# A change to a kernel

A Trainium2 kernel in raw Bass. Each change is traced through the code before it is run; then its result is given, and at the end why.

## The inputs

From the reference program:

~~~python
D_MODEL = 1024
BATCH = 1
SEQ = 512
DEPTH = 1
N_Q_HEADS = 8
N_KV_HEADS = 2
Q_PER_KV = N_Q_HEADS // N_KV_HEADS
HEAD_DIM = D_MODEL // 16
WINDOW = 128
BLOCK = 128
BRANCH_WIDTH = D_MODEL // 2
KV_WIDTH = N_KV_HEADS * HEAD_DIM
LRU_BLOCKS = 8
LRU_BLOCK_DIM = BRANCH_WIDTH // LRU_BLOCKS
CONV_WIDTH = 4
CONV_PAD = (2, 1)
LRU_C = 8.0
SSM_GROUP = 16
SSM_GROUPS = BRANCH_WIDTH // SSM_GROUP
SSM_STATE = 64
N_BRANCH = 3
IN_COLS = BRANCH_WIDTH + 2 * KV_WIDTH + 3 * BRANCH_WIDTH + N_BRANCH * D_MODEL
N_GROUPS = 4
EXPERTS_PER_GROUP = 4
TOP_K = 2
D_EXPERT = D_MODEL // 4
NORM_EPS = 1e-6
MASK_VALUE = -1e30
kernel_name = 'hybrid_gated_swa_rglru_s5_hmoe'
~~~

The reference program's inputs, by name, type and shape:

~~~text
x: float32 [1, 512, 1024]
norm1_g: float32 [1, 1024]
w_in: float32 [1, 1024, 5376]
attn_sink: float32 [1, 8]
lru_conv_w: float32 [1, 4, 512]
lru_conv_b: float32 [1, 512]
lru_w_r: float32 [1, 2, 8, 64, 64]
lru_b_r: float32 [1, 2, 512]
lru_w_i: float32 [1, 2, 8, 64, 64]
lru_b_i: float32 [1, 2, 512]
lru_lambda: float32 [1, 2, 512]
ssm_a_re: float32 [1, 2, 32, 64]
ssm_a_im: float32 [1, 2, 32, 64]
ssm_log_step: float32 [1, 2, 32]
ssm_b_re: float32 [1, 2, 32, 64, 16]
ssm_b_im: float32 [1, 2, 32, 64, 16]
ssm_c_re: float32 [1, 32, 16, 64]
ssm_c_im: float32 [1, 32, 16, 64]
ssm_d: float32 [1, 512]
ssm_w_glu: float32 [1, 512, 1024]
ssm_b_glu: float32 [1, 1024]
w_branch: float32 [1, 3, 512, 1024]
w_out: float32 [1, 1024, 1024]
norm2_g: float32 [1, 1024]
moe_w_group: float32 [1, 1024, 4]
moe_b_group: float32 [1, 4]
moe_w_expert: float32 [1, 1024, 16]
moe_b_expert: float32 [1, 16]
moe_w1: float32 [1, 4, 4, 1024, 256]
moe_w3: float32 [1, 4, 4, 1024, 256]
moe_w2: float32 [1, 4, 4, 256, 1024]
final_norm_g: float32 [1024]
~~~

## The kernel

This version passes the check below. Parts that the changes do not touch are left out, as marked.

~~~python
import numpy as np
import concourse.bass as bass
from concourse import mybir
from contextlib import ExitStack
T, D = 512, 1024
P = 128
NT, KT = T // P, D // P
NQ, NKV, HD = 8, 2, 64
GQ = NQ // NKV
BW = D // 2
CT = BW // P
NBR = 3
# ... lines 13 to 16 left out
CONV = 4
LB = 64
LRU_C = 8.0
G, C, N = 32, 16, 64
L = 8
NC = T // L
GP = G // 2
E, FE, NGRP = 16, 256, 4
SLAB = 2048
# ... lines 26 to 35 left out
def constants():
# ... lines 37 to 45 left out
    c[:, K_DLT:K_DLT + C] = (p[:, None] % C) == np.arange(C)[None, :]
# ... lines 47 to 49 left out
class Ring:
    def __init__(self, size):
        self.size, self.jobs = size, []
    def add(self, key, by):
        self.jobs.append((key, by))
    def index(self, key):
        return next(n for n, (k, _) in enumerate(self.jobs) if k == key)
    def emptied(self, n):
        by = self.jobs[n][1]
        return by, sum(1 for _, b in self.jobs[:n + 1] if b == by)
def key_blocks(nb):
    lo, hi = max(0, nb - 1), min(NT - 1, nb + 1)
    return lo, hi - lo + 1
SSM_STEPS = {
    (0, 1): [("K", 0)], (0, 2): [("M", 0)], (0, 3): [("K", 1)], (0, 4): [("M", 1), ("Y1", 0)], (0, 5): [("Y2", 0)],
    (0, 6): [("Y3", 0)], (0, 7): [("K", 2), ("Y1", 1)],
# ... lines 66 to 78 stand in the diff
    return order + [("g", b, d) for b in (0, 2) for d in range(KT)]
def plan():
    big, tp, sc = Ring(4), Ring(2), Ring(2)
    tp.add("prm", "a")
    tp.add("s5p", "v")
    for k in range(KT):
        tp.add(("x", k), "v")
    for step, arg in EARLY:
        if step == "P":
            big.add(arg, "a")
        if step == "C":
            for r in range(2):
                tp.add(("c", r), "v")
        if step == "G":
            for w in range(2):
                for d in range(2):
                    big.add(("lru", arg, w, d), "a")
        if step == "X":
            for half in range(2):
                tp.add(("x2", arg, half), "a")
        if step == "U":
            tp.add(("U", arg), "v")
        if step == "W":
            for g4 in range(4):
                tp.add(("w", arg, g4), "a")
# ... lines 104 to 109 stand in the diff
    for d in range(KT):
        for i in range(GQ if d + 1 < KT else 0):
            sc.add(("s", d + 1, i), "v")
        for k in range(key_blocks(d // 2)[1]):
            tp.add(("p", d, k), "av"[k % 2])
        if d + 1 < KT:
            big.add(("g", 1, d + 1), "a")
        big.add(("pv", d), "v")
        big.add(("p", 1, d), "v")
    for b in (0, 2):
        for d in range(KT):
            big.add(("g", b, d), "a")
            if b == 0:
                big.add(("p", 0, d), "v")
            for step, ct in SSM_STEPS.get((b, d), []):
                if step == "K":
                    sc.add(("kf", ct), "v")
                    sc.add(("kb", ct), "v")
                if step == "Y1":
                    for h in range(2):
                        big.add(("y1", ct, h), "a")
                if step == "Y2":
                    tp.add(("y2", ct, 0), "v")
                    tp.add(("y2", ct, 1), "v")
                if step == "Y3":
                    tp.add(("y3", ct), "a")
    for n in range(CT):
        big.add(("z1", n), "a")
        big.add(("z0", n), "v")
    for d in range(KT):
        big.add(("p", 2, d), "v")
    for t in range(NT):
        for h in range(2):
            big.add(("wo", t, h), "v")
    for t in range(NT):
        for h in range(2):
            tp.add(("h2", t, h), "av"[h])
    sc.add("logits", "v")
    sc.add("rank", "v")
    return big, tp, sc
def hybrid_block(nc, x, norm1_g, w_in, attn_sink, conv_w, conv_b, w_r, b_r, w_i, b_i, lam,
# ... lines 151 to 155 left out
    MUL, ADD, SUB, MAX = ALU.mult, ALU.add, ALU.subtract, ALU.max
# ... lines 157 to 160 left out
    with ctx:
        def sb(name, shape, dt=f32):
            return ctx.enter_context(nc.sbuf_tensor(name, shape, dt))
        def sem(name):
            return ctx.enter_context(nc.semaphore(name))
# ... lines 166 to 179 left out
        with ExitStack() as early:
            hnh = early.enter_context(nc.sbuf_tensor("hnh", [P, KT, T], f32r))
            hnl = early.enter_context(nc.sbuf_tensor("hnl", [P, KT, T], f32r))
# ... lines 183 to 197 left out
        xrp = sb("xrp", [P, CT * (T + CONV - 1)])
        xc = sb("xc", [P, CT * T])
        r1 = sb("r1", [P, 6 * SLAB])
        X = sb("X", [P, 4 * GP * (NC + 1)])
        U = sb("U", [P, G * NC])
        bb = sb("bb", [P, 4, GP, C])
        cc = sb("cc", [P, 2, GP, C])
# ... lines 205 to 208 left out
        dskip = sb("dskip", [2 * C, GP])
        dd = sb("dd", [2 * C, GP, C])
        slot_i = sb("slot_i", [P, 2, NT], i32)
        idx = sb("idx", [P, IW, 2], i32)
        ntot = sb("ntot", [1, 1], i32)
        ident = cst[:, K_ID:K_ID + P]
        xt = r1[:, 0:4096].rearrange("p (t d) -> p t d", t=NT)
        xs = r1[:, 4096:8192].rearrange("p (t d) -> p t d", t=NT)
        mixed = mix[:, :].rearrange("p (k t) -> p k t", k=KT)
        oatt, olru = [act[:, i * 2048:(i + 1) * 2048].rearrange("p (c t) -> p c t", c=CT) for i in range(2)]
        ossm = U[:, :].rearrange("p (c t) -> p c t", c=CT)
        branch_in = (oatt, olru, ossm)
        uT = oatt
        xrv = xrp[:, :].rearrange("p (c t) -> p c t", c=CT)
        xcv = xc[:, :].rearrange("p (c t) -> p c t", c=CT)
        Xv = X[:, :].rearrange("p (d g s) -> p d g s", d=4, g=GP)
        Xd = X[:, :].rearrange("p (d r g s) -> p d r g s", d=2, r=2, g=GP)
        Uv = U[:, :].rearrange("p (g k) -> p g k", g=G)
        wri = mix[:, 0:1024].rearrange("p (w d c j) -> p w d c j", w=2, d=2, c=CT)
# ... lines 228 to 241 stand in the diff
        pT = r1[:, 9216:10752].rearrange("p (k q) -> p k q", k=3)
        prows = r1[0:R_END, 11264:11264 + P]
        srows = r1[0:96, 11392:11392 + P]
        lstep = r1[0:96, 11520:11522]
        s5p = r1[:, 11522:11618]
        cs = r1[:, 11618:11682].rearrange("p (i g) -> p i g", i=2)
        s5t = r1[:, 11776:12288].rearrange("p (i g) -> p i g", i=16)
        cp = r1[:, 0:4608].rearrange("p (b d g m) -> p b d g m", b=2, d=4, g=4)
        tmpC, tmpD = r1[:, 4608:5184], r1[:, 5184:5760]
        kx = r1[0:2 * C, 5760:6720].rearrange("p (g m) -> p g m", g=4)
        y1 = r1[:, 6720:7232].rearrange("p (g k) -> p g k", g=8)
        y2 = r1[0:NC, 7232:8256].rearrange("p (j g c) -> p j g c", j=L, g=8)
        mms = [(late[:, 0:1024], late[:, 1024:2048], r1[:, 8256:9280], r1[:, 9280:10304])[i]
               .rearrange("p (g m) -> p g m", g=8) for i in range(CT)]
        sct = late[:, 2048:2176].rearrange("p (i d g) -> p i d g", i=2, d=4)
        x2 = xrp[0:NC, 0:1024].rearrange("p (g j c) -> p g j c", g=8, j=L)
        gbuf = xrp[:, 0:1024].rearrange("p (b t) -> p b t", b=2)
        bbd = xrp[:, 1024:1536].rearrange("p (d g h c) -> p d g h c", d=4, g=4, h=2)
        g2b, fgb = X[:, 0:1024], X[:, 1024:2048]
        wge = X[:, 2048:2208].rearrange("p (k c) -> p k c", k=KT)
        bge = X[:, 2208:2228]
        blank = X[:, 2240:2240 + 2 * (NSLOT // P + 2)].bitcast(i32).rearrange("p (n c) -> p n c", c=2)
# ... lines 264 to 266 left out
        w13 = [r1[:, i * 2 * SLAB:(i + 1) * 2 * SLAB].rearrange("p (w k f) -> p w k f", w=2, k=KT) for i in range(2)]
        w2s = [r1[:, (4 + i) * SLAB:(5 + i) * SLAB].rearrange("p (k f) -> p k f", k=2) for i in range(2)]
# ... lines 269 to 271 left out
        yb = U[:, :].rearrange("p (b d) -> p b d", b=2)
# ... lines 273 to 281 left out
        banks = {"big": [ctx.enter_context(nc.psum_tensor(f"big{i}", [P, 512], f32)) for i in range(4)],
                 "tp": [ctx.enter_context(nc.psum_tensor(f"tp{i}", [P, 512], f32)) for i in range(2)],
                 "sc": [ctx.enter_context(nc.psum_tensor(f"sc{i}", [P, 512], f32)) for i in range(2)]}
        rings = {"big": BIG, "tp": TP, "sc": SC}
        full = {r: sem(f"{r}_full") for r in rings}
# ... lines 287 to 293 left out
        dve_step, act_step, pool_step = sem("dve_step"), sem("act_step"), sem("pool_step")
# ... lines 295 to 325 left out
        def branch_slab(slabs, b, n):
            cols = slice(n * 256, n * 256 + 256)
# ... lines 328 to 335 left out
        column = {"u": COL_U, "xr": COL_XR, "gr": COL_GR, "k": COL_K, "v": COL_V}
        for key in ORDER:
            if key[0] == "q":
                q_slab(key[1])
            elif key[0] == "g":
# ... lines 341 to 357 left out
        def index_of(slabs, key):
            return next(n for n, (k, _) in enumerate(slabs) if k == key)
# ... lines 360 to 364 left out
        def pe_bank(eng, ring, key):
            r = rings[ring]
            n = r.index(key)
            if n >= r.size:
                by, count = r.emptied(n - r.size)
                eng.wait_ge(free[ring, by], count)
            return banks[ring][n % r.size]
        def full_bank(eng, ring, key):
            r = rings[ring]
            n = r.index(key)
            eng.wait_ge(full[ring], n + 1)
            return banks[ring][n % r.size]
        def emptied(ring, key):
            by, count = rings[ring].emptied(rings[ring].index(key))
            return free[ring, by], count
# ... lines 380 to 389 left out
        def _(sp):
# ... lines 391 to 459 left out
        def _(pool):
# ... lines 461 to 477 left out
            for ct in range(CT):
# ... lines 479 to 481 left out
                for d in range(2):
                    cols = slice(d * GP + 4 * ct, d * GP + 4 * ct + 4)
                    def power(r):
                        rows = pw[:, r, L - 1::-1, cols] if d == 0 else pw[:, r, 0:L, cols]
                        return bc(rows.rearrange("p j g -> p g j"), 3, C)
# ... lines 487 to 496 left out
            pool.wait_ge(*emptied("sc", ("st", KT - 1)))
# ... lines 498 to 516 left out
            for ct in range(CT):
# ... lines 518 to 521 left out
                for d in range(2):
                    cols = slice(d * GP + 4 * ct, d * GP + 4 * ct + 4)
                    def power_up(r):
                        rows = pw[:, r, 0:L + 1, cols] if d == 0 else pw[:, r, L::-1, cols]
                        return bc(rows.rearrange("p j g -> p g j"), 3, C)
# ... lines 527 to 599 left out
        def _(pe):
            mmul = nc.tensor.matmul
            def turn(dst, src, n=P):
                return nc.tensor.transpose(dst, src, cst[0:n, K_ID:K_ID + n])
# ... lines 604 to 609 left out
            def split_weights(key):
                m = ORDER.index(key)
                pe.wait_ge(*lo_done(m))
                return [w[:, m % 2, :].rearrange("p (k c) -> p k c", k=KT) for w in (wh, wl)]
            def channels(key, w, rhs, ks):
                bank = pe_bank(pe, "big", key)
                for k in range(ks):
                    ins = mmul(bank[:, :], w[:, k, :], rhs[:, k, :], start=(k == 0), stop=(k == ks - 1))
                ins.then_inc(full["big"], 1)
            def project(key):
                w = split_weights(key)
                bank = pe_bank(pe, "big", key)
                for k in range(KT):
                    mmul(bank[:, :], w[0][:, k, :], hnh[:, k, :], start=(k == 0), stop=False)
                    mmul(bank[:, :], w[0][:, k, :], hnl[:, k, :], start=False, stop=False)
                    ins = mmul(bank[:, :], w[1][:, k, :], hnh[:, k, :], start=False, stop=(k == KT - 1))
                ins.then_inc(full["big"], 1)
            def branch(b, d):
                w = plain_weights(("p", b, d // 2)).rearrange("p (k c) -> p k c", k=CT)
                channels(("p", b, d), w[:, :, (d % 2) * P:(d % 2 + 1) * P], branch_in[b], CT)
            pe.wait_ge(cst_in, 32)
            pe.wait_ge(prow_in, 16 * 8)
            turn(pe_bank(pe, "tp", "prm")[:, 0:R_END], prows[:, :], R_END).then_inc(full["tp"], 1)
            pe.wait_ge(srow_in, 16 * 3)
            pe.wait_ge(srows_ready, 1)
            turn(pe_bank(pe, "tp", "s5p")[:, 0:96], srows[:, :], 96).then_inc(full["tp"], 1)
            pe.wait_ge(xs_ready, NT)
            for k in range(KT):
                bank = pe_bank(pe, "tp", ("x", k))
                for t in range(NT):
# ... lines 640 to 655 stand in the diff
                    bank = pe_bank(pe, "tp", ("c", r))
                    for q in range(CT):
                        ins = turn(bank[:, q * P:(q + 1) * P], crow[:, r, q].rearrange("p h n -> p (h n)"))
                    ins.then_inc(full["tp"], 1)
            def lru_gates(ct):
                if ct == 0:
                    pe.wait_ge(lru_w_in, 16 * 8)
                pe.wait_ge(conv_done, ct + 1)
                for w in range(2):
                    for d in range(2):
                        bank = pe_bank(pe, "big", ("lru", ct, w, d))
                        for h in range(2):
                            rows = slice(h * LB, (h + 1) * LB)
# ... lines 669 to 675 stand in the diff
                        ins = turn(bank[0:NC, j * P:(j + 1) * P], uT[:, ct, half * 4 + j::L])
                    ins.then_inc(full["tp"], 1)
            def turn_to_tokens(ct):
                for half in range(2):
                    pe.wait_ge(*emptied("tp", ("x2", ct, half)))
                bank = pe_bank(pe, "tp", ("U", ct))
                for g in range(8):
                    ins = turn(bank[:, g * NC:(g + 1) * NC], x2[:, g].rearrange("p j c -> p (j c)"), NC)
                ins.then_inc(full["tp"], 1)
            def turn_input_matrices(ct):
                pe.wait_ge(wn_ready, 2 * ct + 2)
                for g4 in range(4):
                    bank = pe_bank(pe, "tp", ("w", ct, g4))
                    for q in range(4):
                        ins = turn(bank[:, q * P:(q + 1) * P], wn[:, q, g4, :])
                    ins.then_inc(full["tp"], 1)
            def chunk_inputs(ct):
                pe.wait_ge(*emptied("tp", ("U", ct)))
                for d in (2 * ct, 2 * ct + 1):
                    bank = pe_bank(pe, "sc", ("st", d))
                    for h in range(2):
                        g4 = 2 * (d % 2) + h
                        pe.wait_ge(*emptied("tp", ("w", ct, g4)))
                        for q in range(4):
                            for g2 in range(2):
                                g = 4 * d + 2 * h + g2
                                rhs = Uv[:, g, :] if q < 2 else Uv[:, g, ::-1]
                                ins = mmul(bank[g2 * N:(g2 + 1) * N, (q * 2 + h) * NC:(q * 2 + h + 1) * NC],
                                           wt[:, g4, q, g2 * N:(g2 + 1) * N], rhs, start=True, stop=True)
                    ins.then_inc(full["sc"], 1)
            def scores(u):
                if u == 0:
                    pe.wait_ge(*emptied("big", ("q", CT - 1)))
                nb, h = u // 2, u % 2
                lo, n = key_blocks(nb)
                rows = slice(h * HD, (h + 1) * HD)
                for i in range(GQ):
                    bank = pe_bank(pe, "sc", ("s", u, i))
# ... lines 714 to 724 stand in the diff
                    scores(d + 1)
                nb, h = d // 2, d % 2
                lo, n = key_blocks(nb)
                pe.wait_ge(s_prob, d + 1)
                for k in range(n):
                    bank = pe_bank(pe, "tp", ("p", d, k))
                    for i in range(GQ):
                        ins = turn(bank[:, i * P:(i + 1) * P], prs[d % 2][:, i, k * P:(k + 1) * P])
                    ins.then_inc(full["tp"], 1)
                if d + 1 < KT:
                    project(("g", 1, d + 1))
                bank = pe_bank(pe, "big", ("pv", d))
                for k in range(n):
                    pe.wait_ge(*emptied("tp", ("p", d, k)))
                    ins = mmul(bank[h * HD:(h + 1) * HD, :], vS[:, lo + k, h * HD:(h + 1) * HD], pT[:, k, :],
                               start=(k == 0), stop=(k == n - 1))
# ... lines 741 to 743 left out
            def ssm_kernels(ct):
                pe.wait_ge(cp_ready, 2 * ct + 2)
                pe.wait_ge(bbd_ready, 2 * ct + 2)
                for name, d, off in (("kf", 0, 0), ("kb", 1, C)):
                    bank = pe_bank(pe, "sc", (name, ct))
                    for g4 in range(4):
                        for r in range(2):
                            ins = mmul(bank[0:2 * C, g4 * P:(g4 + 1) * P],
# ... lines 752 to 754 left out
            def ssm_products(ct):
# ... lines 756 to 758 left out
                for g in (0, 2, 4, 6, 1, 3, 5, 7):
                    if g < 2:
                        bank = pe_bank(pe, "big", ("y1", ct, g))
                    dst = bank[:, (g // 2) * NC:(g // 2 + 1) * NC]
                    rows = slice((g % 2) * N, (g % 2 + 1) * N)
                    gp = 4 * ct + g // 2
                    mmul(dst, mms[ct][:, g, :], Uv[:, 8 * ct + g, :], start=True, stop=False)
                    for q in range(4):
                        off = C if q < 2 else 0
                        st = Xv[rows, q, gp, 0:NC] if q < 2 else Xv[rows, q, gp, NC - 1::-1]
                        ins = mmul(dst, cp[rows, ct % 2, q, g // 2, off:off + P], st, start=False, stop=(q == 3))
                    if g >= 6:
                        ins.then_inc(full["big"], 1)
            def ssm_to_chunks(ct):
                pe.wait_ge(*emptied("big", ("y1", ct, 1)))
                for half in range(2):
                    bank = pe_bank(pe, "tp", ("y2", ct, half))
                    for g in range(4):
                        ins = turn(bank[0:NC, g * P:(g + 1) * P], y1[:, 4 * half + g, :])
                    ins.then_inc(full["tp"], 1)
            def ssm_to_channels(ct):
                for half in range(2):
                    pe.wait_ge(*emptied("tp", ("y2", ct, half)))
                bank = pe_bank(pe, "tp", ("y3", ct))
                for j in range(L):
                    ins = turn(bank[:, j * NC:(j + 1) * NC], y2[:, j].rearrange("p g c -> p (g c)"), NC)
                ins.then_inc(full["tp"], 1)
            steps = {"K": ssm_kernels, "Y1": ssm_products, "Y2": ssm_to_chunks, "Y3": ssm_to_channels}
            pe.wait_ge(*emptied("big", ("pv", KT - 1)))
# ... lines 788 to 795 left out
            pe.wait_ge(*emptied("tp", ("y3", CT - 1)))
# ... lines 797 to 804 left out
            def turn_h2(t):
                pe.wait_ge(h2_ready, t + 1)
                for half in range(2):
                    bank = pe_bank(pe, "tp", ("h2", t, half))
                    for k in range(4):
                        ins = turn(bank[:, k * P:(k + 1) * P], h2[:, t, (4 * half + k) * P:(4 * half + k + 1) * P])
                    ins.then_inc(full["tp"], 1)
            def logits(t):
                for half in range(2):
                    pe.wait_ge(*emptied("tp", ("h2", t, half)))
                for k in range(KT):
                    ins = mmul(lb[:, t * (NGRP + E):(t + 1) * (NGRP + E)], h2T[:, t % 2, k, :], wge[:, k, :],
                               start=(k == 0), stop=(k == KT - 1))
                ins.then_inc(full["sc"] if t == NT - 1 else logits_done, 1)
            for t in range(NT):
                for h in range(2):
                    bank = pe_bank(pe, "big", ("wo", t, h))
                    for k in range(KT):
                        w = plain_weights(("wo", h, k // 2)).rearrange("p (k c) -> p k c", k=2)
                        ins = mmul(bank[:, :], mixed[:, k, t * P:(t + 1) * P], w[:, k % 2, :],
                                   start=(k == 0), stop=(k == KT - 1))
                    ins.then_inc(full["big"], 1)
                if t == 0:
                    lb = pe_bank(pe, "sc", "logits")
# ... lines 829 to 836 left out
            rb = pe_bank(pe, "sc", "rank")
            pe.wait_ge(mask_ready, 1)
            for t in range(NT + 1):
                for i in range(min(t + 1, NT)):
                    m = K_TRI if i == t else K_ONE
                    ins = mmul(rb[:, t * E:(t + 1) * E], cst[:, m:m + P], rt[7][:, i, :],
# ... lines 843 to 846 left out
            def turn_rows(i, h, first):
# ... lines 848 to 850 left out
                for k in range(KT):
                    ins = turn(banks["tp"][k // 4][:, (k % 4) * P:(k % 4 + 1) * P], xg[:, h, k * P:(k + 1) * P])
                ins.then_inc(xg_turned, 1)
            def hidden(i, h, first):
# ... lines 855 to 858 left out
                for c in range(KC):
                    pe.wait_ge(w13_lo, i * KC + (c + 1))
                    for k in range(KC_K * c, KC_K * (c + 1)):
                        mmul(bank, xgTh[:, h, k, :], w13h[:, :, k], start=(k == 0), stop=False)
                        mmul(bank, xgTh[:, h, k, :], w13l[:, :, k], start=False, stop=False)
                        ins = mmul(bank, xgTl[:, h, k, :], w13h[:, :, k], start=False, stop=(k == KT - 1))
                    ins.then_inc(hid_full if c == KC - 1 else w13_used, 1)
            def turn_hidden(i, h, first):
# ... lines 867 to 869 left out
                for k in range(2):
                    ins = turn(banks["sc"][1][:, k * P:(k + 1) * P], hh[:, h, k * P:(k + 1) * P])
                ins.then_inc(hT_full, 1)
            def outputs(i, h, second):
# ... lines 874 to 879 left out
                for q in range(2):
                    for k in range(2):
                        ins = mmul(banks["big"][2 * h + q][:, :], hT[:, h, k, :], w[:, k, q * 512:(q + 1) * 512],
# ... lines 883 to 909 left out
        def _(act_e):
            steps = [0]
            fn = nc.scalar.activation
# ... lines 913 to 916 left out
            def emptying(ring, ins):
                ins.then_inc(free[ring, "a"], 1)
# ... lines 919 to 924 left out
            for row, rows, src in ((R_G1, KT, norm1_g.rearrange("(r p) -> r p", p=P)),
# ... lines 926 to 931 left out
                load(prows[row:row + rows, :], src).then_inc(prow_in, 16)
            load(sink, attn_sink.partition_broadcast(P)).then_inc(prow_in, 16)
            load(dskip[:, :], d_skip.rearrange("(g q) -> q g", q=2 * C), allow_slow_non_contiguous=True).then_inc(dskip_in, 16)
# ... lines 935 to 946 left out
            for t in range(NT):
                act_e.wait_ge(x_in, 16 * NT)
                fn(act[:, t * D:(t + 1) * D], xt[:, t, :], ACT.Square, accum_out=ssq[:, t:t + 1]).then_inc(squares, 1)
            act_e.wait_ge(mean_ready, 1)
            fn(rstd, ssq, ACT.Sqrt).then_inc(root_ready, 1)
            act_e.wait_ge(srow_in, 16 * 3)
            fn(lstep[64:96, :], lstep[64:96, :], ACT.Exp).then_inc(step_exp, 1)
            bank = full_bank(act_e, "tp", "prm")
            emptying("tp", fn(prm[:, :], bank[:, 0:R_END], ACT.Copy))
            act_e.wait_ge(free["tp", "a"], 1)
            def split_hi(m):
                if m < len(ORDER):
                    act_e.wait_ge(raw_in[m % WR], slab_count(raw_slabs, m, WR))
                    fn(wh[:, m % 2, :], wraw[:, m % WR, :], ACT.Copy).then_inc(hi_ready, 1)
            def projected(key, dst, f, **more):
                bank = full_bank(act_e, "big", key)
                emptying("big", fn(dst, bank[:, :], f, **more))
                split_hi(ORDER.index(key) + 2)
            for k in range(KT):
                bank = full_bank(act_e, "tp", ("x", k))
                fn(hnh[:, k, :], bank[:, :], ACT.Identity, scale=prm[:, R_G1 + k:R_G1 + k + 1]).then_inc(x_hi, 1)
                if k < 2:
                    split_hi(k)
            act_e.wait_ge(cl_arg, 1)
            fn(lt[:, 1, :], lt[:, 0, :], ACT.Exp).then_inc(cl_exp, 1)
            act_e.wait_ge(s5_arg, 1)
            fn(s5t[:, 1, :], s5t[:, 0, :], ACT.Exp).then_inc(s5_act, 1)
            act_e.wait_ge(s5_arg, 2)
            fn(cs[:, :, :], s5t[:, 2:4, :], ACT.Sin).then_inc(s5_act, 1)
            def softmax_exp(u):
                n = key_blocks(u // 2)[1]
                b = u % 2
                act_e.wait_ge(s_max, u + 1)
                for i in range(GQ):
                    fn(prs[b][:, i, 0:n * P], prs[b][:, i, 0:n * P], ACT.Exp, bias=anm[:, b, i:i + 1],
                       accum_out=asum[:, b, i:i + 1])
                fn(aes[:, b, :], aes[:, b, :], ACT.Exp).then_inc(s_exp, 1)
            def project_out(key):
# ... lines 985 to 991 stand in the diff
                    projected(key, olru[:, key[1], :], ACT.Gelu_apprx_tanh)
                elif key[0] == "u":
                    projected(key, uT[:, key[1], :], ACT.Copy)
                elif key[0] == "q":
                    projected(key, qT[:, key[1], :], ACT.Copy, scale=SCALE)
                else:
                    gate(1, 0)
            def lru_gates(ct):
                if ct:
                    act_e.wait_ge(lru_out, ct)
                else:
                    act_e.wait_ge(cl_ready, 1)
                for w, dst, row in ((0, l_r, R_BR), (1, l_i, R_BI)):
                    for d in range(2):
                        bank = full_bank(act_e, "big", ("lru", ct, w, d))
                        col = row + d * CT + ct
                        emptying("big", fn(dst[:, d, :], bank[:, :], ACT.Sigmoid, bias=prm[:, col:col + 1]))
                act_e.wait_ge(*emptied("big", ("lru", ct, 0, 1)))
                for f, dst in ((ACT.Tanh, l_v), (ACT.Exp, l_a)):
                    for d in range(2):
                        fn(dst[:, d, :], l_r[:, d, :], f, scale=cl[:, d * CT + ct:d * CT + ct + 1]).then_inc(lru_ta, 1)
            def lru_root(ct):
                act_e.wait_ge(lru_q, ct + 1)
                fn(l_q[:, :, :], l_v[:, :, :], ACT.Sqrt).then_inc(lru_s, 1)
            def chunks_out(ct):
                for half in range(2):
                    if ct:
                        act_e.wait_ge(full["tp"], TP.index(("U", ct - 1)) + 1)
                    else:
                        act_e.wait_ge(conv_done, CT)
# ... lines 1022 to 1027 stand in the diff
                for g4 in range(4):
                    bank = full_bank(act_e, "tp", ("w", ct, g4))
                    emptying("tp", fn(wt[:, g4].rearrange("p d n -> p (d n)"), bank[:, :], ACT.Copy))
            def gate(b, d):
                n = gate_n[0]
                gate_n[0] += 1
                if b == 2:
                    dst = sgate[:, d, :]
                else:
                    if n >= 2:
                        act_e.wait_ge(gate_used, n - 1)
                    dst = gbuf[:, n % 2, :]
# ... lines 1040 to 1046 stand in the diff
            for d in range(KT):
                if d + 1 < KT:
                    softmax_exp(d + 1)
                for k in range(0, key_blocks(d // 2)[1], 2):
                    if d:
                        act_e.wait_ge(full["big"], BIG.index(("pv", d - 1)) + 1)
                    bank = full_bank(act_e, "tp", ("p", d, k))
                    emptying("tp", fn(pT[:, k, :], bank[:, :], ACT.Copy))
                if d + 1 < KT:
                    gate(1, d + 1)
            def ssm_matrices(ct):
                act_e.wait_ge(kx_ready, ct + 1)
                for j in range(L):
                    for h in range(2):
                        load(mms[ct][j * C:(j + 1) * C].rearrange("p (g h) m -> p g h m", h=2)[:, :, h, :],
                             kx[h * C:(h + 1) * C, :, (L - 1 - j) * C:(L - 1 - j) * C + P]).then_inc(mm_in, 16)
            def ssm_products(ct):
                for h in range(2):
                    bank = full_bank(act_e, "big", ("y1", ct, h))
                    if ct:
                        act_e.wait_ge(full["tp"], TP.index(("y2", ct - 1, 1)) + 1)
                    emptying("big", fn(y1.rearrange("p (g h) k -> p g h k", h=2)[:, :, h, :],
                                       bank[:, 0:4 * NC].rearrange("p (g k) -> p g k", g=4), ACT.Copy))
            def ssm_to_channels(ct):
                bank = full_bank(act_e, "tp", ("y3", ct))
                emptying("tp", fn(xcv[:, ct, :].rearrange("p (k j) -> p j k", j=L),
# ... lines 1073 to 1080 left out
            for n in range(CT):
                bank = full_bank(act_e, "big", ("z1", n))
# ... lines 1083 to 1086 left out
                emptying("big", fn(gbuf[:, n % 2, :], bank[:, :], ACT.Sigmoid, bias=prm[:, R_BG + CT + n:R_BG + CT + n + 1]))
            def h2_turned(t):
                bank = full_bank(act_e, "tp", ("h2", t, 0))
                if t >= 2:
                    act_e.wait_ge(logits_done, t - 1)
                emptying("tp", fn(h2T[:, t % 2, 0:4], bank[:, :].rearrange("p (k s) -> p k s", k=4), ACT.Copy))
            act_e.wait_ge(full["big"], BIG.index(("p", 2, KT - 1)) + 1)
            for t in range(NT):
                act_e.wait_ge(*emptied("big", ("wo", t, 1)))
                fn(act[:, t * D:(t + 1) * D], xres[:, t, :], ACT.Square, accum_out=ssq2[:, t:t + 1]).then_inc(x1_sq, 1)
                act_e.wait_ge(mean_ready, 2 + t)
                fn(rstd2[:, t:t + 1], ssq2[:, t:t + 1], ACT.Sqrt).then_inc(x1_root, 1)
# ... lines 1099 to 1101 left out
            def rows_in(i, h, second):
# ... lines 1103 to 1105 left out
                for q in range(2):
                    fn(xgTh[:, h, 4 * q:4 * q + 4, :], banks["tp"][q][:, :].rearrange("p (k s) -> p k s", k=4),
                       ACT.Copy).then_inc(rows_hi, 1)
            def w13_parts(i, h, c, first=False):
# ... lines 1110 to 1117 left out
                fn(w13h[:, :, KC_K * c:KC_K * (c + 1)], w13[h][:, :, KC_K * c:KC_K * (c + 1)], ACT.Copy).then_inc(w13_hi, 1)
            def silu(i, h, second):
# ... lines 1120 to 1122 left out
                fn(sg[:, h, :], banks["sc"][0][:, 0:FE], ACT.Silu).then_inc(silu_done, 1)
            def rows_done(i, h):
                act_e.wait_ge(y_full, i + 1)
                act_e.wait_ge(rows_out[h], (i - h) * 8)
                fn(yb[:, h, 0:512], banks["big"][2 * h][:, :], ACT.Copy).then_inc(yb_a, 1)
            act_e.wait_ge(w_arg, 1)
            fn(rg[3], rg[2], ACT.Exp).then_inc(w_exp, 1)
            act_e.wait_ge(w_arg, 2)
            fn(rs[8], rs[7], ACT.Exp).then_inc(w_exp, 1)
# ... lines 1132 to 1154 left out
            for t in range(NT):
                act_e.wait_ge(acc_ready, t + 1)
                fn(act[:, t * D:(t + 1) * D], xres[:, t, :], ACT.Square, accum_out=ssq3[:, t:t + 1]).then_inc(out_sq, 1)
                act_e.wait_ge(mean_ready, 2 + NT + t)
                fn(rstd3[:, t:t + 1], ssq3[:, t:t + 1], ACT.Sqrt).then_inc(out_root, 1)
        @block.vector
        def _(dve):
# ... lines 1162 to 1167 left out
            def emptying(ring, ins):
                ins.then_inc(free[ring, "v"], 1)
# ... lines 1170 to 1177 left out
            bank = full_bank(dve, "tp", "s5p")
            emptying("tp", nc.vector.tensor_copy(s5p[:, :], bank[:, 0:96]))
            dve.wait_ge(*emptied("tp", "prm"))
            for k in range(KT):
                bank = full_bank(dve, "tp", ("x", k))
                dve.wait_ge(x_hi, k + 1)
                emptying("tp", stt(hnl[:, k, :], bank[:, :], prm[:, R_G1 + k:R_G1 + k + 1],
                                   hnh[:, k, :].bitcast(f32), MUL, SUB))
# ... lines 1186 to 1201 left out
            dve.wait_ge(*emptied("tp", "s5p"))
# ... lines 1203 to 1234 left out
            sr, si = bc(q[7], 2, C), bc(q[8], 2, C)
# ... lines 1236 to 1241 left out
            for lo, n, by in ((1, 1, 1), (1, 2, 2), (1, 4, 4)):
                xr_, xi_ = pw[:, 0, lo:lo + n, :], pw[:, 1, lo:lo + n, :]
                yr_, yi_ = bc(pw[:, 0, by, :], 1, n), bc(pw[:, 1, by, :], 1, n)
                dst = slice(lo + by, lo + by + n)
# ... lines 1246 to 1253 left out
            for d in range(2):
                cols = slice(d * GP, (d + 1) * GP)
# ... lines 1256 to 1260 left out
            tt(dd[:, :, :], bc(dskip[:, :], 2, C), bc(cst[0:2 * C, K_DLT:K_DLT + C], 1, GP), MUL).then_inc(s5_tab, 1)
            def softmax_max(u):
# ... lines 1263 to 1266 left out
                for i in range(GQ):
                    bank = full_bank(dve, "sc", ("s", u, i))
# ... lines 1269 to 1271 left out
                    emptying("sc", nc.vector.tensor_tensor_reduce(
                        out=prs[b][:, i, 0:n * P], in0=bank[:, 0:n * P], in1=btab[:, h, off:off + n * P], scale=1.0,
                        scalar=sink[:, h:h + 1], op0=ADD, op1=MAX, accum_out=am[:, b, i:i + 1]))
                dve.wait_ge(*emptied("sc", ("s", u, GQ - 1)))
# ... lines 1276 to 1286 left out
            def rest_of(key):
# ... lines 1288 to 1290 left out
                if key[0] == "xr":
                    convolve(key[1])
            def convolve(ct):
                dve.wait_ge(pad_zero, 2)
                dve.wait_ge(*emptied("big", ("xr", ct)))
# ... lines 1296 to 1300 left out
            def c_out(_):
                for r in range(2):
                    bank = full_bank(dve, "tp", ("c", r))
                    for h in range(2):
                        rows = slice(h * N, (h + 1) * N)
                        src = bank[rows, :].rearrange("p (g h c) -> p g h c", h=2, c=C)[:, :, h, :]
                        ins = nc.vector.tensor_copy(cc[rows, r], src)
                    emptying("tp", ins)
            def lru_squares(ct):
                dve.wait_ge(*emptied("big", ("lru", ct, 1, 1)))
                dve.wait_ge(conv_done, CT)
                tt(l_i[:, :, :], l_i[:, :, :], bc(xcv[:, ct, :], 1, 2), MUL)
                dve.wait_ge(lru_ta, 4 * ct + 2)
                link(ts(l_q[:, :, :], l_v[:, :, :], -1.0, 1.0, MUL, ADD))
                link(nc.vector.reciprocal(l_q[:, :, :], l_q[:, :, :]))
                stt(l_v[:, :, :], l_v[:, :, :], -2.0, l_q[:, :, :], MUL, MUL).then_inc(lru_q, 1)
            def lru_scans(ct):
                dve.wait_ge(lru_s, ct + 1)
                dve.wait_ge(lru_ta, 4 * ct + 4)
                link(tt(l_i[:, :, :], l_i[:, :, :], l_q[:, :, :], MUL))
                nc.vector.tensor_tensor_scan(l_v[:, 0, :], l_a[:, 0, :], l_i[:, 0, :], 0.0, MUL, ADD)
                link(nc.vector.tensor_tensor_scan(l_v[:, 1, ::-1], l_a[:, 1, ::-1], l_i[:, 1, ::-1], 0.0, MUL, ADD))
                link(tt(l_v[:, 0, :], l_v[:, 0, :], l_v[:, 1, :], ADD))
                dve.wait_ge(*emptied("big", ("gr", ct)))
                tt(olru[:, ct, :], olru[:, ct, :], l_v[:, 0, :], MUL).then_inc(lru_out, 1)
            def tokens_out(ct):
                bank = full_bank(dve, "tp", ("U", ct))
                emptying("tp", nc.vector.tensor_copy(Uv[:, 8 * ct:8 * ct + 8, :].rearrange("p g k -> p (g k)"), bank[:, :]))
            def chunk_inputs_out(ct):
                dve.wait_ge(x_zero, 1)
                for d in (2 * ct, 2 * ct + 1):
                    bank = full_bank(dve, "sc", ("st", d))
                    emptying("sc", nc.vector.tensor_copy(Xv[:, :, 2 * d:2 * d + 2, 1:NC + 1],
# ... lines 1334 to 1339 left out
            work = {"P": rest_of, "C": c_out, "G": lru_squares, "H": lru_scans, "U": tokens_out,
                    "S": chunk_inputs_out, "A": first_softmax}
            for step, arg in EARLY:
                if step in work:
                    work[step](arg)
            gate_n = [0]
            def gated(b, d):
                bank = full_bank(dve, "big", ("p", b, d))
                dve.wait_ge(*emptied("big", ("g", b, d)))
                g = sgate[:, d, :] if b == 2 else gbuf[:, gate_n[0] % 2, :]
                gate_n[0] += 1
                if b == 1:
                    emptying("big", tt(mixed[:, d, :], bank[:, :], g, MUL))
                    dve.wait_ge(*emptied("big", ("p", b, d)))
                    dve.nop().then_inc(gate_used, 1)
                else:
                    emptying("big", tt(g, bank[:, :], g, MUL))
                    dve.wait_ge(*emptied("big", ("p", b, d)))
                    tt(mixed[:, d, :], mixed[:, d, :], g, ADD).then_inc(gate_used, 1)
            for d in range(KT):
# ... lines 1360 to 1363 left out
                for k in range(1, key_blocks(d // 2)[1], 2):
                    if d:
                        dve.wait_ge(full["big"], BIG.index(("pv", d - 1)) + 1)
                    bank = full_bank(dve, "tp", ("p", d, k))
                    emptying("tp", nc.vector.tensor_copy(pT[:, k, :], bank[:, :]))
                if d + 1 < KT:
                    softmax_scale(d + 1)
                rows = slice((d % 2) * HD, (d % 2 + 1) * HD)
                bank = full_bank(dve, "big", ("pv", d))
                emptying("big", nc.vector.tensor_copy(oatt[rows, :, (d // 2) * P:(d // 2 + 1) * P],
                                                      bank[rows, :].rearrange("p (i q) -> p i q", i=GQ)))
                gated(1, d)
            def block_diagonal(ct):
                if ct:
                    dve.wait_ge(full["sc"], SC.index(("kb", ct - 1)) + 1)
                for h in range(2):
                    rows = slice(h * N, (h + 1) * N)
                    nc.vector.tensor_copy(bbd[rows, :, :, h, :], bb[rows, :, 4 * ct:4 * ct + 4, :]).then_inc(bbd_ready, 1)
            def lag_kernels(ct):
                kf = full_bank(dve, "sc", ("kf", ct))[0:2 * C, :].rearrange("p (g m) -> p g m", g=4)
                kb = full_bank(dve, "sc", ("kb", ct))[0:2 * C, :].rearrange("p (g m) -> p g m", g=4)
                if ct:
                    dve.wait_ge(mm_in, 16 * 2 * L * ct)
                link(nc.vector.tensor_copy(kx[:, :, (L - 1) * C:], kf))
                emptying("sc", tt(kx[:, :, (L - 1) * C:L * C], kx[:, :, (L - 1) * C:L * C], kb[:, :, (L - 1) * C:], ADD))
                emptying("sc", nc.vector.tensor_copy(kx[:, :, 0:(L - 1) * C], kb[:, :, 0:(L - 1) * C]))
                dve.wait_ge(*emptied("sc", ("kb", ct)))
                tt(kx[:, :, (L - 1) * C:L * C], kx[:, :, (L - 1) * C:L * C], dd[:, 4 * ct:4 * ct + 4, :], ADD).then_inc(kx_ready, 1)
            def ssm_to_chunks(ct):
                for half in range(2):
                    if ct and half == 0:
                        dve.wait_ge(full["tp"], TP.index(("y3", ct - 1)) + 1)
                    bank = full_bank(dve, "tp", ("y2", ct, half))
                    emptying("tp", nc.vector.tensor_copy(
                        y2[:, :, 4 * half:4 * half + 4, :].rearrange("p j g c -> p g j c"),
                        bank[0:NC, :].rearrange("p (g j c) -> p g j c", g=4, j=L)))
            link(nc.vector.memset(xrp[:, 1024:1536], 0.0))
# ... lines 1401 to 1414 left out
            for n in range(CT):
                bank = full_bank(dve, "big", ("z0", n))
                dve.wait_ge(*emptied("big", ("z1", n)))
                col = prm[:, R_BG + n:R_BG + n + 1]
                ins = stt(ossm[:, n, :], bank[:, :], col, gbuf[:, n % 2, :], ADD, MUL)
                emptying("big", ins)
                dve.wait_ge(*emptied("big", ("z0", n)))
# ... lines 1422 to 1424 left out
            def h2_turned(t):
                bank = full_bank(dve, "tp", ("h2", t, 1))
                if t >= 2:
                    dve.wait_ge(logits_done, t - 1)
                emptying("tp", nc.vector.tensor_copy(h2T[:, t % 2, 4:8], bank[:, :].rearrange("p (k s) -> p k s", k=4)))
            dve.wait_ge(x_again, 16 * NT)
            dve.wait_ge(late_in, 16 * 6)
            for t in range(NT):
                for h in range(2):
                    bank = full_bank(dve, "big", ("wo", t, h))
                    half = xres[:, t, h * 512:(h + 1) * 512]
                    emptying("big", tt(half, bank[:, :], half, ADD))
# ... lines 1437 to 1445 left out
            bank = full_bank(dve, "sc", "logits")
            emptying("sc", tt(lg, bank[:, 0:NT * (NGRP + E)].rearrange("p (t c) -> p t c", t=NT), bc(bge, 1, NT), ADD))
            dve.wait_ge(*emptied("sc", "logits"))
            lgg, lge = lg[:, :, 0:NGRP], lg[:, :, NGRP:]
            def top(mask, values, peak, score, rank, n):
                link(nc.vector.tensor_reduce(peak, values, AX.X, MAX))
                link(tt(score, values, bc(peak, 2, n), ALU.is_equal))
                link(tt(score, score, bc(cst[:, K_REV:K_REV + n], 1, NT), MUL))
                link(nc.vector.tensor_reduce(rank, score, AX.X, MAX))
# ... lines 1455 to 1467 left out
            link(nc.vector.tensor_reduce(rs[9], rg[3], AX.X, ADD))
# ... lines 1469 to 1478 left out
            dve.wait_ge(*emptied("sc", "rank"))
# ... lines 1480 to 1515 left out
                nc.vector.tensor_copy(yb[:, h, 512:1024], banks["big"][2 * h + 1][:, :]).then_inc(yb_v, 1)
# ... lines 1517 to 1566 left out
    ins, args = {}, []
# ... lines 1568 to 1575 left out
~~~

## The check

Each version is built for the chip and then run in the instruction-level simulator with its race detector on. The run must end, and the outputs must be finite and agree with the reference within bounds. A version can fail by a data race, a semaphore race, a deadlock, NaN or inf, wrong values, a read of memory that it has not written, or a refusal by the build. The simulator fills memory that was never written with NaN and refuses most reads of bytes that still belong to an earlier tile.

## Change 1, to the kernel above

~~~diff
--- before.py
+++ after.py
@@ -66,13 +66,13 @@
     (2, 0): [("M", 2), ("Y2", 1)], (2, 1): [("Y3", 1)], (2, 2): [("K", 3), ("Y1", 2)], (2, 3): [("M", 3), ("Y2", 2)],
     (2, 4): [("Y3", 2)], (2, 5): [("Y1", 3)], (2, 6): [("Y2", 3)], (2, 7): [("Y3", 3)],
 }
-EARLY = [("P", ("xr", 0)), ("P", ("xr", 1)), ("P", ("xr", 2)), ("P", ("xr", 3)), ("C", 0),
-         ("P", ("gr", 0)), ("G", 0), ("P", ("gr", 1)), ("H", 0), ("P", ("gr", 2)), ("P", ("gr", 3)),
-         ("G", 1), ("P", ("u", 0)), ("H", 1), ("P", ("u", 1)), ("P", ("u", 2)),
-         ("G", 2), ("P", ("u", 3)), ("H", 2), ("X", 0), ("P", "k"), ("U", 0), ("X", 1), ("P", "v"), ("U", 1),
-         ("G", 3), ("P", ("q", 0)), ("H", 3), ("X", 2), ("P", ("q", 1)), ("U", 2), ("X", 3), ("W", 0),
-         ("P", ("q", 2)), ("U", 3), ("S", 0), ("W", 1), ("P", ("q", 3)), ("S", 1), ("W", 2), ("A", 0),
-         ("P", ("g", 1, 0)), ("S", 2), ("W", 3), ("S", 3)]
+EARLY = [("P", ("xr", 0)), ("P", ("xr", 1)), ("P", ("xr", 2)), ("P", ("xr", 3)), ("C", 0), ("P", ("u", 0)),
+         ("G", 0), ("P", ("gr", 0)), ("H", 0), ("P", ("u", 1)), ("P", ("u", 2)),
+         ("G", 1), ("P", ("gr", 1)), ("H", 1), ("P", ("u", 3)), ("X", 0), ("W", 0), ("P", "k"), ("U", 0), ("X", 1),
+         ("G", 2), ("P", ("gr", 2)), ("H", 2), ("S", 0), ("U", 1), ("X", 2), ("P", "v"), ("W", 1), ("U", 2), ("X", 3),
+         ("P", ("gr", 3)), ("S", 1), ("U", 3), ("G", 3), ("P", ("q", 0)), ("H", 3), ("W", 2), ("V", 0),
+         ("P", ("q", 1)), ("S", 2), ("P", ("q", 2)), ("W", 3), ("P", ("q", 3)), ("S", 3), ("A", 0),
+         ("P", ("g", 1, 0))]
 def gates_order():
     order = [arg for step, arg in EARLY if step == "P"]
     order += [("g", 1, d) for d in range(1, KT)]
@@ -104,6 +104,8 @@
         if step == "S":
             for h in range(2):
                 sc.add(("st", 2 * arg + h), "v")
+        if step == "V":
+            tp.add("v", "a")
         if step == "A":
             for i in range(GQ):
                 sc.add(("s", 0, i), "v")
@@ -228,14 +230,16 @@
         btmp = mix[:, 1024:2048].rearrange("p (a g c) -> p a g c", a=2, g=2 * GP)
         bin_ = mix[:, 2048:3072].rearrange("p (r g c) -> p r g c", r=2, g=2 * GP)
         crow = mix[:, 3072:4096].rearrange("p (r t h n) -> p r t h n", r=2, t=CT, h=2)
-        l_r, l_i, l_v, l_a, l_q = [r1[:, 6144 + i * 1024:7168 + i * 1024].rearrange("p (d t) -> p d t", d=2)
-                                   for i in range(5)]
+        l_r, l_i, l_v, l_a = [r1[:, 6144 + i * 1024:7168 + i * 1024].rearrange("p (d t) -> p d t", d=2)
+                              for i in range(4)]
+        l_q = r1[:, 0:1024].rearrange("p (d t) -> p d t", d=2)
         wn = mix[:, 1024:3072].rearrange("p (d g m) -> p d g m", d=4, g=4)
         tmpA, tmpB = mix[:, 3072:3584], mix[:, 3584:4096]
         wt = late[:, 0:2048].rearrange("p (b d n) -> p b d n", b=4, d=4)
         sgate = act[:, :].rearrange("p (k t) -> p k t", k=KT)
         qT = r1[:, 0:2048].rearrange("p (a t) -> p a t", a=GQ)
         kT = r1[:, 2048:2560]
+        vT = r1[:, 10752:11264]
         vS = r1[:, 2560:3072].rearrange("p (a t) -> p a t", a=NT)
         btab = r1[:, 3072:6144].rearrange("p (h k) -> p h k", h=NQ)
         prs = [r1[:, 6144 + i * 1536:7680 + i * 1536].rearrange("p (h k) -> p h k", h=GQ) for i in range(2)]
@@ -640,16 +644,12 @@
                     ins = turn(bank[:, t * P:(t + 1) * P], xs[:, t, k * P:(k + 1) * P])
                 ins.then_inc(full["tp"], 1)
             pe.wait_ge(*emptied("tp", ("x", KT - 1)))
-            def project_v(key):
-                w = split_weights(key)
-                bank = pe_bank(pe, "big", key)
+            def turn_values(_):
+                pe.wait_ge(*emptied("big", "v"))
+                bank = pe_bank(pe, "tp", "v")
                 for t in range(NT):
-                    rows = slice(t * P, (t + 1) * P)
-                    for k in range(KT):
-                        mmul(bank[:, rows], hnh[:, k, rows], w[0][:, k, :], start=(k == 0), stop=False)
-                        mmul(bank[:, rows], hnh[:, k, rows], w[1][:, k, :], start=False, stop=False)
-                        ins = mmul(bank[:, rows], hnl[:, k, rows], w[0][:, k, :], start=False, stop=(k == KT - 1))
-                ins.then_inc(full["big"], 1)
+                    ins = turn(bank[:, t * P:(t + 1) * P], vT[:, t * P:(t + 1) * P])
+                ins.then_inc(full["tp"], 1)
             def turn_c(_):
                 pe.wait_ge(early_in, 16 * 8)
                 for r in range(2):
@@ -669,7 +669,7 @@
                             ins = mmul(bank[rows, :], wri[rows, w, d, ct, :], xcv[rows, ct, :], start=True, stop=True)
                         ins.then_inc(full["big"], 1)
             def turn_to_chunks(ct):
-                pe.wait_ge(*emptied("big", ("u", CT - 1)))
+                pe.wait_ge(*emptied("big", ("u", ct)))
                 for half in range(2):
                     bank = pe_bank(pe, "tp", ("x2", ct, half))
                     for j in range(4):
@@ -714,11 +714,9 @@
                     mmul(bank[:, 0:n * P], qT[rows, i, nb * P:(nb + 1) * P], kT[rows, lo * P:(lo + n) * P],
                          start=True, stop=True).then_inc(full["sc"], 1)
             work = {"P": project, "C": turn_c, "G": lru_gates, "X": turn_to_chunks, "U": turn_to_tokens,
-                    "W": turn_input_matrices, "S": chunk_inputs, "A": scores}
+                    "W": turn_input_matrices, "S": chunk_inputs, "V": turn_values, "A": scores}
             for step, arg in EARLY:
-                if arg == "v":
-                    project_v(arg)
-                elif step in work:
+                if step in work:
                     work[step](arg)
             for d in range(KT):
                 if d + 1 < KT:
@@ -985,7 +983,7 @@
                 if key == "k":
                     projected(key, kT, ACT.Copy)
                 elif key == "v":
-                    projected(key, vS.rearrange("p t c -> p (t c)"), ACT.Copy)
+                    projected(key, vT, ACT.Copy)
                 elif key[0] == "xr":
                     projected(key, xrv[:, key[1], 2:T + 2], ACT.Copy)
                 elif key[0] == "gr":
@@ -1022,6 +1020,9 @@
                     bank = full_bank(act_e, "tp", ("x2", ct, half))
                     emptying("tp", fn(x2[:, :, half * 4:half * 4 + 4, :].rearrange("p g j c -> p j g c"),
                                       bank[0:NC, :].rearrange("p (j g c) -> p j g c", j=4, g=8), ACT.Copy))
+            def values_out(_):
+                bank = full_bank(act_e, "tp", "v")
+                emptying("tp", fn(vS.rearrange("p t c -> p (t c)"), bank[:, :], ACT.Copy))
             def input_matrices_out(ct):
                 if ct:
                     act_e.wait_ge(full["sc"], SC.index(("st", 2 * ct - 1)) + 1)
@@ -1040,7 +1041,7 @@
                 projected(("g", b, d), dst, ACT.Sigmoid)
             gate_n = [0]
             work = {"P": project_out, "G": lru_gates, "H": lru_root, "X": chunks_out, "W": input_matrices_out,
-                    "A": softmax_exp}
+                    "V": values_out, "A": softmax_exp}
             for step, arg in EARLY:
                 if step in work:
                     work[step](arg)
~~~

### Trace

1. The hunks, in order.
 - `EARLY`: reorders P, G, H, X, U, W and S. It adds `("V", 0)` and moves `v`, `gr` and `u` around.
 - `plan()`: adds tp job `"v"`, emptied by "a".
 - Views: `l_q` moves from r1[10240:11264] to r1[0:1024]. `vT` is new at r1[10752:11264].
 - PE: `project_v` goes and `turn_values` comes (four turns into a tp bank). `v` now goes through `project`.
 - PE `turn_to_chunks`: waits for `("u", ct)` in place of `("u", CT - 1)`.
 - PE dispatch: gains V and drops the `v` special case.
 - ACT: `v` is copied to `vT`. `values_out` copies the tp bank to `vS`. Dispatch gains V.

2. Values path. `project` leaves w.T @ hn in the bank: 128 channels by 512 tokens. ACT copies it to vT [128, 512]. `turn_values` waits `emptied("big", "v")`, then turns four 128x128 blocks, so block t holds tokens by channels. That is the layout of `vS` [P, NT, 128], the same as `project_v` gave. `"v"` is taken from tp once by PE and emptied once by ACT, and `plan()` declares it by "a". The bank is 512 fp32 = 2 KiB, one full bank. This closes.

3. Bytes of vT, 10752 to 11263. pT ends at 10752 and prows begins at 11264. l_a is i=3, so r1[9216:10240]. The old l_q, 10240:11264, would have overlapped vT, but it has moved. This closes on the view lines.

4. X and the uT wait. PE reads `uT[:, ct, half * 4 + j::L]`, only column block ct. ACT writes that block in `projected(key, uT[:, key[1], :], ...)`. With ct=0, u0 is projected long before X0. For ct=1, 2 and 3, u1, u2 and u3 all precede X1. x2 overlays xrp[0:1024]; `chunks_out` waits `conv_done, CT` at ct=0 and the full of `("U", ct - 1)` later. In EARLY, U0 precedes X1, U1 precedes X2 and U2 precedes X3. This closes.

5. W and S. wt is single-buffered. For W ct, ACT waits on full sc of `("st", 2 * ct - 1)`, that is S(ct-1).
 - W1 comes after S0, W2 after S1 and W3 after S2 in the new list, so no cycle arises there.
 - S(ct) needs U(ct) and W(ct): S0 follows W0 and U0, S1 follows W1 and U1, S2 follows W2 and U2, S3 follows W3 and U3.
 - The pool lines that fill wn are left out. `turn_input_matrices` waits `wn_ready, 2 * ct + 2`.

6. l_q in its new bytes: who else uses r1[0:1024]? `w13[0]` covers 0:4096, and belongs to the expert phase. xt covers 0:4096, and it is read before `xs_ready` and the x turns, ahead of EARLY. `cp` at 0:4608 belongs to a later phase. qT is r1[0:2048] with a=4, so q0 is 0:512 and q1 is 512:1024. l_q is [P, 2, 512]: direction 0 is 0:512 and direction 1 is 512:1024. So q0 shares every byte with l_q[:, 0] and q1 every byte with l_q[:, 1].

7. Do the lifetimes overlap? The tail of EARLY reads G3, P q0, H3, W2, V0, P q1. The users of l_q for ct=3 are:
 - DVE at G3: `ts(l_q, l_v, -1.0, 1.0, ...)`, the reciprocal in place, then `stt(l_v, l_v, -2.0, l_q, ...)` with `lru_q`.
 - ACT at H3: waits `lru_q, 4`, then `fn(l_q, l_v, ACT.Sqrt)` with `lru_s`.
 - DVE at H3: waits `lru_s, 4` and `lru_ta`, then `tt(l_i, l_i, l_q, MUL)`.
 
 ACT writes q0 to r1[0:512] between its G3 and its H3. Then its own Sqrt writes 0:1024 over it. Nothing rewrites q0 before `scores(0)` reads `qT[rows, i, ...]` with i=0. Head slot 0 of the queries would therefore hold square roots of the recurrence terms for every query block. That alone is a certain value fault.

8. Is ACT's q0 write ordered against DVE's G3 work on l_q? Before it, ACT has issued the tanh and exp pairs of `lru_gates(3)`. For q0 it waits only in `full_bank(act_e, "big", key)`. PE fills that bank in `project(q0)` after `lo_done` and `pe_bank`. In ring big, the four lru(3) jobs stand just before q0, so q0 waits for job lru(3,0,0) to be emptied, and ACT does that with its sigmoid. No wait there comes from `lru_squares(3)`.

9. The remaining link is `lo_done(14)` for q0 (ORDER: xr0-3, u0, gr0, u1, u2, gr1, u3, k, gr2, v, gr3, q0, q1). The body of `rest_of` is left out. ACT's half of the split runs two slabs ahead: `split_hi(ORDER.index(key) + 2)`, after slabs 0 and 1 in the x loop. If DVE's half has the same lead, slab 14 is finished at `rest_of("v")`, before gr3, S1, U3 and G3 in DVE's queue. With a lead of one it is finished at gr3, still before G3. Only with no lead would slab 14's low part follow G3 on DVE and supply an order. With a lead, the q0 write and DVE's l_q write, reciprocal and read are unordered.

10. Second pair: DVE's H3 read of l_q[:, 1] against ACT's write of q1 to 512:1024.
 - ACT waits on `full["big"]` for q1. W2 and V0 in between empty tp through "a" and wait for the full of `("st", 3)`.
 - S1 is before H3 in DVE's queue.
 - The q1 bank waits on lru(3,0,1), emptied by ACT.
 - The low part of q1 (slab 15) would be made at gr3 with lead two or at q0 with lead one, both before H3 on DVE.
 
 So no printed wait makes ACT hold q1 until `lru_scans(3)` has read l_q. ACT waits on `lru_out` only at the next ct in `lru_gates`, and there is no ct=4. The Trainium skill's architecture page says engines run in parallel and only semaphores order them, so this is a second unordered pair.

11. Earlier l_q rounds, ct=0 to 2, touch no q slab. For G1, ACT waits `lru_out, 1` before its sigmoids, so reuse of the l buffers stays ordered. Only ct=3 is exposed.

12. Weighing. The lost q0 is certain and would be wrong values at the end. The unordered l_q/qT accesses between ACT and DVE come earlier in the run, and a race detector meets them first, provided DVE's low split runs ahead as ACT's high split does. The hidden `rest_of` leaves this open. The forecast is a data race on r1[0:1024].

Verdict before the run: it fails with a data race (chance of passing: 3 in 100).

### Result

The version failed with a data race.

~~~text
RaceCondition: Single-core race (core 0)
WRITE(r1) without proper synchronization with prior op WRITE(r1) which is DVE instruction #158, but this WRITE is only synchronized with DVE instructions through #151.
Prior Instruction I-5012 : DVE Reciprocal wait:S[dve_step]>=100 out=[dt.float32@r1_set:[[12288, 128], [1, 1024]]] in=[dt.float32@r1_set:[[12288, 128], [1, 1024]]]  update:S[dve_step]++1
Current Instruction I-4132 : ACT Activation wait:S[big_full]>=31 out=[dt.float32@r1_set:[[12288, 128], [1, 512]]] in=[dt.float32@big2_set:[[512, 128], [1, 512]], 0, 0.125, 0] func=ActivationFunctionType.Copy  update:S[big_emptied_a]++1
~~~

## Trying a fix

Steps 7 to 9 found this. ACT I-4132, scale 0.125, `big_full>=31`, is q0's copy into r1[0:512]; DVE I-5012, #158, is ct=3's reciprocal of `l_q` in r1[0:1024]. ACT is synchronized only through DVE #151. Step 10's q1 write shares the fault.

~~~diff
--- before.py
+++ after.py
@@ -231,7 +231,6 @@
         bin_ = mix[:, 2048:3072].rearrange("p (r g c) -> p r g c", r=2, g=2 * GP)
         crow = mix[:, 3072:4096].rearrange("p (r t h n) -> p r t h n", r=2, t=CT, h=2)
-        l_r, l_i, l_v, l_a = [r1[:, 6144 + i * 1024:7168 + i * 1024].rearrange("p (d t) -> p d t", d=2)
-                              for i in range(4)]
-        l_q = r1[:, 0:1024].rearrange("p (d t) -> p d t", d=2)
+        l_r, l_i, l_v, l_a, l_q = [r1[:, 6144 + i * 1024:7168 + i * 1024].rearrange("p (d t) -> p d t", d=2)
+                                   for i in range(5)]
         wn = mix[:, 1024:3072].rearrange("p (d g m) -> p d g m", d=4, g=4)
         tmpA, tmpB = mix[:, 3072:3584], mix[:, 3584:4096]
@@ -240,5 +239,5 @@
         qT = r1[:, 0:2048].rearrange("p (a t) -> p a t", a=GQ)
         kT = r1[:, 2048:2560]
-        vT = r1[:, 10752:11264]
+        vT = r1[:, 1536:2048]
         vS = r1[:, 2560:3072].rearrange("p (a t) -> p a t", a=NT)
         btab = r1[:, 3072:6144].rearrange("p (h k) -> p h k", h=NQ)
~~~

`l_q` returns to r1[10240:11264], clear of all queries. `vT` takes q3's slot: ACT's `values_out` waits for PE's turns of `vT` before ACT reaches q3, so that overwrite is ordered. `xt` is dead by then. The values path and new order stay. The risk is an unprinted user of the slot, or a second fault from the reordered steps in left-out pool, SP or DVE waits; neither shows in printed lines. Chance of passing: 85 in 100.

The patched version passed the check.

The run confirms that `l_q` back at r1[10240:11264] and `vT` at r1[1536:2048] pass together; the patched version was not run on a chip. The patch cures the fault by separating the bytes, adds no wait and keeps the new step order. It gives up only the separate bytes of `vT`: V must now stay ahead of q3 in `EARLY`. The two moves were not tested apart.

## Why change 1 failed

The deciding rule, from the code: two engines may share bytes only if a wait carries the last user's progress to the next writer. The bank wait before q0 reaches back to a job that ACT itself empties, and by the message all that ACT knows of DVE there stops at #151, before the reciprocal of `lru_squares(3)`. Before the change, `l_q` lay at 10240:11264, disjoint from `qT`. A chip would be harmed: the overview page says that engines synchronize only through semaphores, and ACT's later `Sqrt` overwrites q0 even when the race falls kindly.

The trace in hindsight. The forecast of a data race on r1[0:1024] was right. Steps 6, 8 and 9 decided it: shared bytes, then no wait from `lru_squares(3)` to the q0 copy. Recounted, q0 is ORDER index 14 and ring index 30, and q1 is ring index 31; their banks wait on jobs 26 and 27, both emptied by ACT.

Step 9 rested on the left-out body of `rest_of`. The message settles that doubt as to order, while the exact lead stays unknown. Step 5 left the pool's filling of `wn` open; the passing run shows no fault there. The q1 pair of step 10 and the lost q0 of step 7 were not run to a message. The patched version has neither, because `l_q` and `qT` are disjoint there.

To carry over. When a scratch view moves, whether or not the step order changes too, list every view over its new bytes. Check that the first later write of each comes after the scratch's last use, and that a wait carries this (on one engine, a wait or an explicit drain). The old order also had q0 between G3 and H3, so the move of `l_q` alone would have lost q0.
